# A change to a kernel

A Trainium2 kernel in raw Bass. Each change is traced through the code before it is run; then its result is given, and at the end why.

## The inputs

From the reference program:

~~~python
D_MODEL = 1024
BATCH = 1
SEQ = 512
DEPTH = 1
N_META = 16
HEAD_DIM = 64
SB_HEADS = D_MODEL // (2 * HEAD_DIM)
RW_HEADS = D_MODEL // (2 * HEAD_DIM)
SB_WIDTH = SB_HEADS * HEAD_DIM
RW_WIDTH = RW_HEADS * HEAD_DIM
DECAY_LORA = 64
AAA_LORA = 64
GATE_LORA = 128
RW_SHIFT_WIDTH = 3 * RW_WIDTH + DECAY_LORA + AAA_LORA + GATE_LORA
P_IN = 3 * SB_WIDTH + RW_SHIFT_WIDTH + 2 * D_MODEL
D_FF = -(-8 * D_MODEL // (3 * 256)) * 256
Q_BLOCK = 128
RMS_EPS = 1e-6
GN_EPS = 64e-5
kernel_name = 'hybrid_stickbreak_rwkv7_block'
_drawn_inputs = setup_inputs
def setup_inputs(seed: int = 0) -> dict:
    key = jax.random.key(seed)
    ks = jax.random.split(key, 26)
    nrm = lambda k, shape, s: jax.random.normal(k, shape, jnp.float32) * s
    L = DEPTH
    return {
        'x': nrm(ks[0], (BATCH, SEQ, D_MODEL), 1.0),
        'meta_tokens': nrm(ks[1], (N_META, D_MODEL), 1.0),
        'norm_mix_pre': 1.0 + nrm(ks[2], (L, D_MODEL), 0.05),
        'norm_mix_post': 1.0 + nrm(ks[3], (L, D_MODEL), 0.05),
        'w_in': nrm(ks[4], (L, D_MODEL, P_IN), D_MODEL ** -0.5),
        'rw_shift_mu': jax.random.uniform(ks[5], (L, RW_SHIFT_WIDTH), jnp.float32),
        'rw_decay_up': nrm(ks[6], (L, DECAY_LORA, RW_WIDTH), 0.5 * DECAY_LORA ** -0.5),
        'rw_decay_base': jax.random.uniform(ks[7], (L, RW_WIDTH), jnp.float32, -6.0, -1.0),
        'rw_aaa_up': nrm(ks[8], (L, AAA_LORA, RW_WIDTH), AAA_LORA ** -0.5),
        'rw_aaa_base': nrm(ks[9], (L, RW_WIDTH), 0.1),
        'rw_gate_up': nrm(ks[10], (L, GATE_LORA, RW_WIDTH), GATE_LORA ** -0.5),
        'rw_k_k': 0.85 + nrm(ks[11], (L, RW_WIDTH), 0.1),
        'rw_k_a': 1.0 + nrm(ks[12], (L, RW_WIDTH), 0.1),
        'rw_r_k': nrm(ks[13], (L, RW_HEADS, HEAD_DIM), 0.1),
        'rw_ln_gain': 1.0 + nrm(ks[14], (L, RW_WIDTH), 0.05),
        'rw_ln_bias': nrm(ks[15], (L, RW_WIDTH), 0.02),
        'w_branch_sb': nrm(ks[16], (L, SB_WIDTH, D_MODEL), SB_WIDTH ** -0.5),
        'w_branch_rw': nrm(ks[17], (L, RW_WIDTH, D_MODEL), RW_WIDTH ** -0.5),
        'w_out': nrm(ks[18], (L, D_MODEL, D_MODEL), D_MODEL ** -0.5),
        'norm_ffn_pre': 1.0 + nrm(ks[19], (L, D_MODEL), 0.05),
        'norm_ffn_post': 1.0 + nrm(ks[20], (L, D_MODEL), 0.05),
        'w_ffn_gate': nrm(ks[21], (L, D_MODEL, D_FF), D_MODEL ** -0.5),
        'w_ffn_up': nrm(ks[22], (L, D_MODEL, D_FF), D_MODEL ** -0.5),
        'w_ffn_down': nrm(ks[23], (L, D_FF, D_MODEL), D_FF ** -0.5),
    }
def setup_inputs(seed=0):
    import zlib
    import numpy as np
    out = dict(_drawn_inputs(seed))
    spreads = {}
    factors = {'rw_decay_up': 5.002, 'rw_aaa_base': 2.815, 'rw_ln_bias': 5.548}
    for name, (base, spread) in spreads.items():
        noise = np.random.default_rng([zlib.crc32(name.encode()), seed]).standard_normal(out[name].shape)
        drawn = base * np.exp(spread * noise) if base else spread * noise
        out[name] = __import__('jax').numpy.asarray(drawn.astype(out[name].dtype))
    for name, factor in factors.items():
        out[name] = (out[name] * factor).astype(out[name].dtype)
    return out
~~~

## The kernel

This version passes the check below. Parts that the changes do not touch are left out, as marked.

~~~python
from contextlib import ExitStack
import concourse.bass as bass
from concourse import mybir
F32 = mybir.dt.float32
F32R = mybir.dt.float32r
U8 = mybir.dt.uint8
ALU = mybir.AluOpType
ACT = mybir.ActivationFunctionType
P = 128
D = 1024
SEQ = 512
META = 16
T = META + SEQ
HALF = T // 2
KT = D // P
HD = 64
PAIRS = 4
C = 64
PAD = C - META
NC_ = 1 + SEQ // C
TP = NC_ * C
LEVELS = 6
DFF = 2816
FT = DFF // P
QB = SEQ // P
RMS_EPS = 1e-6
GN_EPS = 64e-5
DEC = 0.6065306597126334
BIG_Z = 40.0
N_ZERO = 9
HIDDEN = -1e30
SQ, SK, SV, RR, RK, RV, XWA, XG, GSB, GRW = 0, 4, 8, 12, 16, 20, 24, 25, 26, 34
V_MU, V_DB, V_AB, V_KK, V_KA, V_RK, V_LG, V_LB = 0, 14, 18, 22, 26, 30, 34, 38
NVEC = 42
K_ID, K_TRI, K_CTRI, K_BLK, K_BDS, K_LE, K_RST = 0, 128, 256, 384, 512, 640, 704
NK = K_RST + T
NB = LEVELS * P
RAW = 4
SPL = 2
BLOCKS = (4, 0, 1, 2, 3)
ORDER = [("xwa", XWA, 0), ("xg", XG, 0)]
# ... lines 42 to 44 left out
N_IN = len(ORDER)
AHEAD = 3
MERGE = []
for _j in range(KT + AHEAD):
    if _j >= AHEAD:
        MERGE += [("branch", _j - AHEAD)]
    if _j < KT:
        MERGE += [("gate_sb", _j), ("gate_rw", _j)]
U_MIX = N_IN
U_OUT = U_MIX + 3 * KT
U_FFN = U_OUT + KT
U_DOWN = U_FFN + 2 * FT
N_UNITS = U_DOWN + FT
N_FFN_LOOP = 2 * FT // RAW
assert U_FFN % SPL == 0 and 2 * FT % RAW == 0 and RAW % SPL == 0
PREP_PE = ["decay", "aaa", "norm"]
PREP_ACT = ["sig", "ksq", "aaa", "inc", "inv", "exc", "rnorm"]
PREP_DVE = ["csum", "max", "recip", "kkn", "a", "bneg", "b", "k_a", "kmod", "rk"]
PREP_POOL = ["csum_x", "kk", "chunk", "r", "k"]
INV_ITEMS = {"B": ([], [], [], ["b0", "b1"]),
# ... lines 65 to 68 left out
SEQ_ITEMS = {"K": ([], [], [], ["k0", "k1", "a0", "a1", "kh", "bh"]),
# ... lines 70 to 74 left out
ATT_ITEMS = {**{f"Q{_j}": ([f"Q{_j}"], [f"z{_j}"], [], [f"m{_j}"] if _j < 4 else []) for _j in range(5)},
# ... lines 76 to 82 left out
ITEMS = {"inv": INV_ITEMS, "seq": SEQ_ITEMS, "att": ATT_ITEMS}
POST_PE = ["mean0", "mean1", "var0", "var1", "gate0", "gate1"]
POST_ACT = ["sq0", "sq1", "sqrt0", "sqrt1", "hi0", "hi1"]
POST_DVE = ["centre0", "centre1", "var0", "recip0", "var1", "recip1"] + \
           ["norm0", "gain0", "norm1", "gain1", "out0", "out1"]
POST_POOL = ["bonus0", "bonus1", "lo0", "lo1"]
# ... lines 89 to 91 left out
TAIL_FFN = ["silu", "act", "hi", "lo"]
TAIL_2 = [f"{s}{b}" for b in range(QB) for s in ("ms", "rec")] + \
         [f"{s}{b}" for b in range(QB) for s in ("z", "res")]
FFN_AT = len(TAIL_1)
LAST_AT = FFN_AT + FT * len(TAIL_FFN)
def after(steps, n, step):
    return n * len(steps) + steps.index(step) + 1
def mixing_order():
# ... lines 100 to 112 left out
    rounds = half * (NC_ - 1) + len(inverse) + 2
    order = [("inv", 0, "B")]
    taken = 0
    for r in range(rounds):
# ... lines 117 to 123 left out
        lots = [[("inv", c, inverse[r - half * c]) for c in range(e, NC_, 2) if 0 <= r - half * c < len(inverse)]
                for e in range(2)] + [seq]
        for i, lot in enumerate(lots):
            order += lot
            upto = (3 * r + i + 1) * len(att) // (3 * rounds)
            order += att[taken:upto]
            taken = upto
    return order
MIXING = mixing_order()
MIX_PE, MIX_ACT, MIX_DVE, MIX_POOL = (
    [(kind, n, step) for kind, n, item in MIXING for step in ITEMS[kind][item][e]] for e in range(4))
def upto(steps, kind, n, step):
    return steps.index((kind, n, step)) + 1
def build(nc, x, meta, w_in, w_sb, w_rw, w_out, w_g, w_u, w_d, decay_up, aaa_up, gate_up,
          vecs, g_mix_pre, g_mix_post, g_ffn_pre, g_ffn_post, kf, kb, out):
    with ExitStack() as ctx:
        def sem(name):
            return ctx.enter_context(nc.semaphore(name))
# ... lines 142 to 144 left out
        def sb(name, shape, dt=F32):
            size = 1
            for n in shape[1:]:
                size *= n
            size *= 1 if dt == U8 else 4
            t = nc.alloc_sbuf_tensor_at(name, shape, dt, offset=cursor[0])
            cursor[0] += (size + 31) // 32 * 32
            assert cursor[0] <= end, (name, cursor[0], end)
            return t
        raw_at = cursor[0]
        raw = [sb(f"w_raw{i}", [P, 1024]) for i in range(RAW)]
        w_hi, w_lo, split_at = [], [], []
        for i in range(SPL):
            split_at.append(cursor[0])
            w_hi.append(sb(f"w_hi{i}", [P, 1024], F32R))
            w_lo.append(sb(f"w_lo{i}", [P, 1024], F32R))
        consts = sb("consts", [P, NK])
        bytes_ = sb("byte_masks", [P, NB], U8)
# ... lines 163 to 171 left out
        reset = consts[:, K_RST:K_RST + T]
        h_hi = sb("h_hi", [P, KT, T], F32R)
        h_lo = sb("h_lo", [P, KT, T], F32R)
        ffn_at = cursor[0]
        qT = sb("qT", [P, PAIRS, SEQ])
# ... lines 177 to 218 left out
        def bd(name):
            return sb(name, [P, PAIRS, P])
        def st(name):
            return sb(name, [P, PAIRS, C])
# ... lines 223 to 230 left out
        NS = 1280 + SEQ
# ... lines 232 to 242 left out
        cursor[0] = mix_at
        mg_hi = sb("merged_hi", [P, KT, SEQ], F32R)
        mg_lo = sb("merged_lo", [P, KT, SEQ], F32R)
        sig_t = [sb(f"sig_t{i}", [P, SEQ]) for i in range(2 * AHEAD)]
        mrg_t = [sb(f"merge_t{i}", [P, SEQ]) for i in range(2)]
# ... lines 248 to 264 left out
        act_at = cursor[0]
        act_hi = sb("act_hi", [P, FT, SEQ], F32R)
        act_lo = sb("act_lo", [P, FT, SEQ], F32R)
        ffn_t = [sb(f"ffn_t{i}", [P, SEQ]) for i in range(2)]
        ffn_u = [sb(f"ffn_u{i}", [P, SEQ]) for i in range(2)]
        cursor[0] = act_at
        ztok = [sb(f"z_tok{b}", [P, D]) for b in range(QB)]
        psum = ctx.enter_context(nc.psum_tensor("psum", [P, 8, 512], F32))
        def bank(b, n=512):
            return psum[:, b, 0:n]
        def both(b):
            return psum[:, b:b + 2, 0:HALF]
        def halves(ap):
            return ap.rearrange("p (a b) -> p a b", a=2)
        def quads(b, n):
            return psum[:, b, 0:PAIRS * n].rearrange("p (q n) -> p q n", q=PAIRS)
# ... lines 281 to 288 left out
        w_hi_done = sem("w_hi_done")
        w_split = sem("w_split")
        w_used = sem("w_used")
        n_sq = sem("norm_sq")
        n_dve = sem("norm_dve")
# ... lines 294 to 316 left out
        gate_out = sem("gate_out")
        mrg_dve = sem("merge_dve")
        mrg_hi = sem("merge_hi")
        tail_sq = sem("tail_sq")
        tail_rs = sem("tail_rs")
        tail_dve = sem("tail_dve")
        f_sig = sem("ffn_sig")
        n_rows = sem("norm_rows_free")
        stored = sem("stored")
        block = ctx.enter_context(nc.Block())
        def tile_of(w, f):
            return w[:, f * P:(f + 1) * P].rearrange("(k p) n -> p k n", p=P)
        def raw3(u, k=KT):
            return raw[u % RAW][:, 0:k * P].rearrange("p (k n) -> p k n", k=k)
        def load_unit(sp, u):
            if u >= RAW:
                sp.wait_ge(w_split, u - RAW + 1)
            if u < U_MIX:
                sp.dma_start(raw3(u), tile_of(w_in, ORDER[u][1])).then_inc(w_in_raw[u % RAW], 16)
            elif u < U_OUT:
                kind, j = MERGE[u - U_MIX]
                if kind == "branch":
                    half = KT // 2
                    sp.dma_start(raw3(u)[:, 0:half], tile_of(w_sb, j)).then_inc(w_in_raw[u % RAW], 16)
                    sp.dma_start(raw3(u)[:, half:KT], tile_of(w_rw, j)).then_inc(w_in_raw[u % RAW], 16)
                else:
                    f = (GSB if kind == "gate_sb" else GRW) + j
                    sp.dma_start(raw3(u), tile_of(w_in, f)).then_inc(w_in_raw[u % RAW], 16)
            elif u < U_FFN:
                k = u - U_OUT
                sp.dma_start(raw[u % RAW][:], w_out[k * P:(k + 1) * P, :]).then_inc(w_in_raw[u % RAW], 16)
            else:
                k = u - U_DOWN
                sp.dma_start(raw[u % RAW][:], w_d[k * P:(k + 1) * P, :]).then_inc(w_in_raw[u % RAW], 16)
        def landed(u):
            n = sum(1 + (U_MIX <= v < U_OUT and MERGE[v - U_MIX][0] == "branch")
                    for v in range(u % RAW, u + 1, RAW))
            return 16 * n
        def hi_unit(act, u):
            act.wait_ge(w_in_raw[u % RAW], landed(u))
            if u >= SPL:
                act.wait_ge(w_used, u - SPL + 1)
            nc.scalar.activation(w_hi[u % SPL][:], raw[u % RAW][:], ACT.Copy).then_inc(w_hi_done, 1)
        def lo_unit(dve, u):
            dve.wait_ge(w_hi_done, u + 1)
            nc.vector.tensor_sub(w_lo[u % SPL][:], raw[u % RAW][:],
                                 w_hi[u % SPL][:].bitcast(F32)).then_inc(w_split, 1)
        def products(u, w0, outs, xh, xl, kts, last=False):
            hi, lo = w_hi[u % SPL], w_lo[u % SPL]
            n = 0
            total = 3 * len(kts)
            for i, k in enumerate(kts):
                for w, xs in ((hi, xh), (hi, xl), (lo, xh)):
                    for o, (c0, c1) in outs:
                        mm = nc.tensor.matmul(o, w[:, (w0 + i) * P:(w0 + i + 1) * P], xs[:, k, c0:c1],
                                              start=(n == 0), stop=(n == total - 1))
                    n += 1
            return mm
        WIDTH = [SEQ - P * j for j in range(QB)] + [SEQ]
        OFF = [sum(WIDTH[:j]) for j in range(QB + 1)]
        KEYS = [(META + P * j, P) for j in range(QB)] + [(0, META)]
        PART = (slice(0, NS // 2), slice(NS // 2, NS))
        I0, I1 = (0, 2), (1, 3)
        S0, S1 = 4, 5
        CBANK, QBANK = 6, 7
        def cols(c):
            return slice(c * C, (c + 1) * C)
        def top(ap, h):
            return ap[h * C:(h + 1) * C, :, h * C:(h + 1) * C]
        def y_of(p):
            return ar[:, 0, p, C:TP]
        @block.sync
        def _(sp):
# ... lines 390 to 401 left out
            for u in range(2, U_FFN):
                if u == U_OUT + RAW:
                    sp.wait_ge(w_used, U_OUT)
                    for i, g in enumerate((g_mix_post, g_ffn_pre, g_ffn_post)):
                        sp.dma_start(grows[:, i, :], g.to_broadcast([P, D])).then_inc(rows_in, 16)
                    sp.dma_start(resid[:], x.rearrange("(b p) d -> p b d", p=P)).then_inc(resid_in, 16)
# ... lines 408 to 410 left out
            with sp.Fori(0, N_FFN_LOOP) as i:
                for s in range(RAW):
                    sp.wait_ge(w_split, i * RAW + (U_FFN + s - RAW + 1))
                    f = i * (RAW // 2) + s // 2
                    w = (w_g, w_u)[s % 2]
                    sl = (U_FFN + s) % RAW
                    sp.dma_start(raw[sl][:, :].rearrange("p (k n) -> p k n", k=KT),
                                 w.rearrange("(k p) n -> p k n", p=P)[:, :, bass.ds(f * P, P)]
                                 ).then_inc(w_in_raw[sl], 16)
            for u in range(U_DOWN, N_UNITS):
                load_unit(sp, u)
            for b in range(QB):
                sp.wait_ge(tail_dve, LAST_AT + TAIL_2.index(f"res{b}") + 1)
                sp.dma_start(out[b * P:(b + 1) * P, :], resid[:, b, :]).then_inc(stored, 16)
            sp.wait_ge(stored, 16 * QB)
        @block.gpsimd
        def _(pool):
# ... lines 428 to 435 left out
            for p in range(PAIRS):
# ... lines 437 to 441 left out
                pool.wait_ge(shifted, 2 + 3 * p + 2)
                g.tensor_scalar(kkn[:], kp[p % 2][:], vcol[:, V_KK + p:V_KK + p + 1], None,
                                ALU.mult).then_inc(prep_pool, 1)
                pool.wait_ge(prep_act, after(PREP_ACT, p, "inc"))
# ... lines 446 to 456 left out
            g.memset(zs[0][:, OFF[4]:NS], 0.0).then_inc(mix_zero, 1)
            pool.wait_ge(w_used, N_IN)
            g.memset(zs[1][:, OFF[4]:NS], 0.0).then_inc(mix_zero, 1)
            pool.wait_ge(mix_zero, N_ZERO)
# ... lines 461 to 494 left out
            for r in range(PAIRS // 2):
# ... lines 496 to 499 left out
                for q in range(2):
                    pool.wait_ge(post_act, after(POST_ACT, r, f"hi{q}"))
                    p = 2 * r + q
                    g.tensor_sub(orw_lo[:, p, :], yo[q][:], orw_hi[:, p, :].bitcast(F32)).then_inc(post_pool, 1)
        def late_items():
            gates = [m for m in MERGE if m[0] != "branch"][:2 * AHEAD]
            it = iter(range(2 * AHEAD))
            items = [("osb", 0)]
            for r in range(2):
                items += [("mean", r), ("unit", next(it)), ("var", r), ("unit", next(it)), ("gate", r),
                          ("unit", next(it))]
            return items + [("unit", i) for i in range(2 * AHEAD, len(MERGE))]
        LATE = late_items()
        def gate_no(i):
            kind, j = MERGE[i]
            return 2 * j + (kind == "gate_rw")
        def norm_cols(b):
            return (0, META) if b == 4 else (META + P * b, P)
        @block.scalar
        def _(act):
            s_ = nc.scalar
            def norm_hi(n, width, c0):
                for h in range(2):
                    act.wait_ge(n_tp, n + h + 1)
                    s_.activation(h_hi[:, 4 * h:4 * h + 4, c0:c0 + width], quads((n + h) % 4, width),
                                  ACT.Copy).then_inc(n_hi, 1)
            def square(i):
                b = BLOCKS[i]
                n = META if b == 4 else P
                act.wait_ge(x_in[b], 16)
                s_.activation(xn[b][0:n, :], xb[b][0:n, :], ACT.Square,
                              accum_out=small[0:n, b:b + 1]).then_inc(n_sq, 1)
            def root(i):
                b = BLOCKS[i]
                act.wait_ge(n_dve, 2 * i + 3)
                s_.activation(small[:, 24 + b:25 + b], small[:, 16 + b:17 + b], ACT.Sqrt).then_inc(n_rs, 1)
# ... lines 536 to 549 left out
            n_shift = 0
            for u, (kind, f, p) in enumerate(ORDER):
                act.wait_ge(w_used, u + 1)
                if u == 0:
                    act.wait_ge(edge, 9)
# ... lines 555 to 566 left out
                else:
                    s_.activation(qT[:, p, :], bank(2 * (u % 2)), ACT.Copy, scale=HD ** -0.5).then_inc(in_out, 1)
                if u + 2 != U_MIX + 1:
                    hi_unit(act, u + 2)
# ... lines 571 to 660 left out
            for kind, i in LATE:
# ... lines 662 to 678 left out
                if kind == "unit":
                    u = U_MIX + i
                    what, j = MERGE[i]
                    act.wait_ge(w_used, u + 1)
                    if what == "branch":
                        hi_unit(act, u + 2)
                        act.wait_ge(mrg_dve, 4 * j + 3)
                        s_.activation(mg_hi[:, j, :], mrg_t[0][:], ACT.Copy).then_inc(mrg_hi, 1)
                    else:
                        n = gate_no(i)
                        if j >= AHEAD:
                            act.wait_ge(mrg_dve, 4 * (j - AHEAD) + 2)
                        s_.activation(sig_t[n % (2 * AHEAD)][:], bank(n % 2), ACT.Sigmoid).then_inc(gate_out, 1)
                        hi_unit(act, u + 2)
            for k in range(KT):
                hi_unit(act, U_OUT + k + 2)
            def tail_squares(n):
                for b in range(QB):
                    s_.activation(ztok[b][:], psum[:, 2 * b:2 * b + 2, :], ACT.Square,
                                  accum_out=small[:, b:b + 1]).then_inc(tail_sq, 1)
            act.wait_ge(w_used, U_FFN)
            tail_squares(0)
            for b in range(QB):
                act.wait_ge(tail_dve, TAIL_1.index(f"rec{b}") + 1)
                s_.activation(small[:, 24 + b:25 + b], small[:, 16 + b:17 + b], ACT.Sqrt).then_inc(tail_rs, 1)
            for b in range(QB):
                act.wait_ge(tail_dve, TAIL_1.index(f"res{b}") + 1)
                s_.activation(ztok[b][:], resid[:, b, :], ACT.Square,
                              accum_out=small[:, b:b + 1]).then_inc(tail_sq, 1)
            for b in range(QB):
                act.wait_ge(tail_dve, TAIL_1.index(f"rec_f{b}") + 1)
                s_.activation(small[:, 24 + b:25 + b], small[:, 16 + b:17 + b], ACT.Sqrt).then_inc(tail_rs, 1)
            for b in range(QB):
                norm_hi(10 + 2 * b, P, P * b)
            with act.Fori(0, N_FFN_LOOP) as i:
                for s in range(RAW):
                    u0 = U_FFN + s
                    act.wait_ge(w_used, i * RAW + (u0 + 1))
                    if s % 2 == 0:
                        t = s // 2
                        act.wait_ge(tail_dve, i * (2 * len(TAIL_FFN)) + (FFN_AT + (t - 2) * len(TAIL_FFN) + 1))
                        s_.activation(ffn_t[t][:], bank(2 * t), ACT.Sigmoid).then_inc(f_sig, 1)
                    v = u0 + 2
                    act.wait_ge(w_in_raw[v % RAW], i * 16 + landed(v))
                    s_.activation(w_hi[v % SPL][:], raw[v % RAW][:], ACT.Copy).then_inc(w_hi_done, 1)
            for k in range(2, FT):
                hi_unit(act, U_DOWN + k)
            act.wait_ge(w_used, N_UNITS)
            tail_squares(1)
            for b in range(QB):
                act.wait_ge(tail_dve, LAST_AT + TAIL_2.index(f"rec{b}") + 1)
                s_.activation(small[:, 24 + b:25 + b], small[:, 16 + b:17 + b], ACT.Sqrt).then_inc(tail_rs, 1)
        @block.vector
        def _(dve):
            v_ = nc.vector
            def norm_lo(n, width, c0):
                for h in range(2):
                    dve.wait_ge(n_hi, n + h + 1)
                    v_.tensor_sub(h_lo[:, 4 * h:4 * h + 4, c0:c0 + width], quads((n + h) % 4, width),
                                  h_hi[:, 4 * h:4 * h + 4, c0:c0 + width].bitcast(F32)).then_inc(n_lo, 1)
            def mean(i):
                b = BLOCKS[i]
                dve.wait_ge(n_sq, i + 1)
                v_.tensor_scalar(small[:, 8 + b:9 + b], small[:, b:b + 1], 1.0 / D, RMS_EPS,
                                 ALU.mult, ALU.add).then_inc(n_dve, 1)
                dve.wait_ge(n_dve, 2 * i + 2)
                v_.reciprocal(small[:, 16 + b:17 + b], small[:, 8 + b:9 + b]).then_inc(n_dve, 1)
            v_.memset(small[:, 0:6], 1.0).then_inc(n_dve, 1)
            mean(0)
            for i, b in enumerate(BLOCKS):
                n = META if b == 4 else P
                if i + 1 < len(BLOCKS):
# ... lines 751 to 766 left out
            n_shift = 0
            for u, (kind, f, p) in enumerate(ORDER):
                if kind in ("xwa", "xg", "r", "k", "v"):
                    st = stage[n_shift % 3]
# ... lines 771 to 796 left out
                if q in range(PAIRS) and step == 1:
                    dve.wait_ge(prep_pe, after(PREP_PE, q, "norm"))
                    v_.tensor_scalar(halves(ksq[:]), both(4), 1e-24, None, ALU.max).then_inc(prep_dve, 1)
                    dve.wait_ge(prep_dve, after(PREP_DVE, q, "max"))
                    v_.reciprocal(rnorm[:], ksq[:]).then_inc(prep_dve, 1)
# ... lines 802 to 820 left out
            dve.wait_ge(mix_zero, N_ZERO)
            dve.wait_ge(w_split, U_MIX + 1)
            v_.tensor_copy(tri_r[:], consts[:, K_TRI:K_TRI + 2 * P]).then_inc(tri_ok, 1)
            def pairs_of(ap):
                return ap.unsqueeze(1).to_broadcast([P, PAIRS, ap.shape[1]])
            def twice(ap):
                return ap.unsqueeze(2).to_broadcast([P, PAIRS, 2, C])
            def bd4(ap):
                return ap.rearrange("p q (h n) -> p q h n", h=2)
            def mask4(ap):
                return ap.rearrange("p (h n) -> p h n", h=2).unsqueeze(1).to_broadcast([P, PAIRS, 2, C])
            for kind, n, s in MIXING:
# ... lines 833 to 862 left out
                if kind == "att" and s == "M":
# ... lines 864 to 867 left out
                    for i in (1, 0):
                        v_.tensor_scalar(sp_[:, PART[i]], zs[h % 2][:, PART[i]], BIG_Z, None,
                                         ALU.min).then_inc(mix_dve, 1)
                if kind == "att" and s[0] == "L":
# ... lines 872 to 874 left out
                if kind == "att" and s[0] == "H":
                    part = PART[int(s[1])]
                    dve.wait_ge(mix_dve, upto(MIX_DVE, "att", h, f"max{s[1]}"))
                    v_.tensor_copy(sp_hi[:, part], sp_[:, part]).then_inc(mix_dve, 1)
                    dve.wait_ge(mix_dve, upto(MIX_DVE, "att", h, f"hi{s[1]}"))
                    v_.tensor_sub(sp_lo[:, part], sp_[:, part], sp_hi[:, part].bitcast(F32)).then_inc(mix_dve, 1)
                if kind == "att" and s[0] == "C":
# ... lines 882 to 887 left out
            for kind, i in LATE:
                if kind == "osb":
                    lo_unit(dve, U_MIX + 1)
                if kind == "mean":
                    for q in range(2):
                        dve.wait_ge(post_pe, after(POST_PE, i, f"mean{q}"))
                        y = y_of(2 * i + q)
                        v_.scalar_tensor_tensor(y, bank(4 + q), -1.0 / HD, y, ALU.mult, ALU.add).then_inc(post_dve, 1)
                if kind == "var":
                    for q in range(2):
                        dve.wait_ge(post_pe, after(POST_PE, i, f"var{q}"))
                        if i:
                            dve.wait_ge(post_act, after(POST_ACT, i - 1, f"sqrt{q}"))
                        v_.tensor_scalar(yvar[q][:], bank(6 + q), 1.0 / HD, GN_EPS, ALU.mult, ALU.add).then_inc(post_dve, 1)
                        dve.wait_ge(post_dve, after(POST_DVE, i, f"var{q}"))
                        v_.reciprocal(yrec[q][:], yvar[q][:]).then_inc(post_dve, 1)
                if kind == "gate":
# ... lines 905 to 912 left out
                    for q in range(2):
                        p = 2 * i + q
                        dve.wait_ge(post_pool, after(POST_POOL, i, f"bonus{q}"))
                        dve.wait_ge(post_pe, after(POST_PE, i, f"gate{q}"))
                        v_.tensor_mul(yo[q][:], bank(4 + q), y_of(p)).then_inc(post_dve, 1)
                if kind == "unit":
                    u = U_MIX + i
                    what, j = MERGE[i]
                    lo_unit(dve, u + 2)
                    if what == "branch":
                        n = 2 * j
                        dve.wait_ge(w_used, u + 1)
                        dve.wait_ge(gate_out, n + 2)
                        if j:
                            dve.wait_ge(mrg_dve, 4 * j)
                        b = 2 + 2 * (j % 2)
                        v_.tensor_mul(mrg_t[0][:], bank(b), sig_t[n % (2 * AHEAD)][:]).then_inc(mrg_dve, 1)
                        v_.tensor_mul(mrg_t[1][:], bank(b + 1), sig_t[(n + 1) % (2 * AHEAD)][:]).then_inc(mrg_dve, 1)
                        dve.wait_ge(mrg_dve, 4 * j + 2)
                        v_.tensor_add(mrg_t[0][:], mrg_t[0][:], mrg_t[1][:]).then_inc(mrg_dve, 1)
                        dve.wait_ge(mrg_hi, j + 1)
                        v_.tensor_sub(mg_lo[:, j, :], mrg_t[0][:], mg_hi[:, j, :].bitcast(F32)).then_inc(mrg_dve, 1)
            for k in range(KT):
                lo_unit(dve, U_OUT + k + 2)
            def mean_square(at, steps, b, name, squares):
                dve.wait_ge(tail_sq, squares)
                v_.tensor_scalar(small[:, 8 + b:9 + b], small[:, b:b + 1], 1.0 / D, RMS_EPS,
                                 ALU.mult, ALU.add).then_inc(tail_dve, 1)
                dve.wait_ge(tail_dve, at + steps.index(f"ms{name}{b}") + 1)
                v_.reciprocal(small[:, 16 + b:17 + b], small[:, 8 + b:9 + b]).then_inc(tail_dve, 1)
            def add_normed(at, steps, b, row, roots):
                dve.wait_ge(tail_rs, roots)
                v_.scalar_tensor_tensor(ztok[b][:].rearrange("p (a n) -> p a n", a=2), psum[:, 2 * b:2 * b + 2, :],
                                        small[:, 24 + b:25 + b], grows[:, row, :].rearrange("p (a n) -> p a n", a=2),
                                        ALU.mult, ALU.mult).then_inc(tail_dve, 1)
                dve.wait_ge(tail_dve, at + steps.index(f"z{b}") + 1)
                v_.tensor_add(resid[:, b, :], resid[:, b, :], ztok[b][:]).then_inc(tail_dve, 1)
            for b in range(QB):
                mean_square(0, TAIL_1, b, "", b + 1)
# ... lines 952 to 957 left out
            for b in range(QB):
                dve.wait_ge(tail_rs, QB + b + 1)
                v_.scalar_tensor_tensor(ztok[b][:], resid[:, b, :], small[:, 24 + b:25 + b],
                                        grows[:, 1, :], ALU.mult, ALU.mult).then_inc(tail_dve, 1)
            for b in range(QB):
                norm_lo(10 + 2 * b, P, P * b)
            with dve.Fori(0, N_FFN_LOOP) as i:
                per = 2 * len(TAIL_FFN)
                for s in range(RAW):
                    u0 = U_FFN + s
                    v = u0 + 2
                    dve.wait_ge(w_hi_done, i * RAW + (v + 1))
                    v_.tensor_sub(w_lo[v % SPL][:], raw[v % RAW][:], w_hi[v % SPL][:].bitcast(F32)).then_inc(w_split, 1)
                    if s % 2 == 1:
                        t = s // 2
                        at = FFN_AT + t * len(TAIL_FFN)
                        dve.wait_ge(f_sig, i * 2 + (t + 1))
                        v_.tensor_mul(ffn_t[t][:], bank(2 * t), ffn_t[t][:]).then_inc(tail_dve, 1)
                        dve.wait_ge(tail_dve, i * per + (at + 1))
                        v_.tensor_mul(ffn_u[t][:], bank(2 * t + 1), ffn_t[t][:]).then_inc(tail_dve, 1)
                        dve.wait_ge(tail_dve, i * per + (at + 2))
                        tile = i * 2 + t
                        v_.tensor_scalar(act_hi[:, bass.ds(tile, 1), :], ffn_u[t][:].unsqueeze(1), 1.0, None,
                                         ALU.mult).then_inc(tail_dve, 1)
                        dve.wait_ge(tail_dve, i * per + (at + 3))
                        v_.tensor_tensor(act_lo[:, bass.ds(tile, 1), :], ffn_u[t][:].unsqueeze(1),
                                         act_hi[:, bass.ds(tile, 1), :].bitcast(F32),
                                         ALU.subtract).then_inc(tail_dve, 1)
            for k in range(2, FT):
                lo_unit(dve, U_DOWN + k)
            for b in range(QB):
                mean_square(LAST_AT, TAIL_2, b, "", 2 * QB + b + 1)
            for b in range(QB):
                add_normed(LAST_AT, TAIL_2, b, 2, 2 * QB + b + 1)
        @block.tensor
        def _(pe):
            t_ = nc.tensor
            def norm_transpose(n, src, width):
                for h in range(2):
                    if n + h >= 4:
                        pe.wait_ge(n_lo, n + h - 3)
                    for k in range(4):
                        f = (4 * h + k) * P
                        mm = t_.transpose(quads((n + h) % 4, width)[:, k, :], src[0:width, f:f + P],
                                          ident[0:width, 0:width])
                    mm.then_inc(n_tp, 1)
            pe.wait_ge(ident_in, 16)
            for i, b in enumerate(BLOCKS):
                pe.wait_ge(n_x, i + 1)
                norm_transpose(2 * i, xn[b][:, :], META if b == 4 else P)
            pe.wait_ge(vec_in, 16)
            t_.transpose(psum[:, 7, 0:NVEC], vrow[:], ident[0:NVEC, 0:NVEC]).then_inc(vec_tp, 1)
            pe.wait_ge(n_lo, 10)
            pe.wait_ge(vec_ok, 2)
            for u, (kind, f, p) in enumerate(ORDER):
                pe.wait_ge(w_split, u + 1)
                if u >= 2:
                    pe.wait_ge(in_out, u - 1)
                b = 2 * (u % 2)
                if kind == "sq":
                    outs = [(bank(b), (META, T))]
                else:
                    outs = [(bank(b, HALF), (0, HALF)), (bank(b + 1, HALF), (HALF, T))]
                products(u, 0, outs, h_hi, h_lo, range(KT)).then_inc(w_used, 1)
                q, step = divmod(u - 5, 4)
                hv = ((0, HALF), (HALF, T))
                if u == 2:
                    pe.wait_ge(const_in, 16 * 5)
                if q in range(PAIRS) and step == 0:
                    pe.wait_ge(lora_act, 1)
                    if q:
                        pe.wait_ge(prep_dve, after(PREP_DVE, q - 1, "max"))
                    for i, (c0, c1) in enumerate(hv):
                        mm = t_.matmul(bank(4 + i, HALF), lora[0:64, q * P:q * P + P], twx[0:64, c0:c1], start=True, stop=True)
                    mm.then_inc(prep_pe, 1)
                if q - 1 in range(PAIRS) and step == 0:
                    pe.wait_ge(prep_dve, after(PREP_DVE, q - 1, "rk"))
                    for i, (c0, c1) in enumerate(hv):
                        mm = t_.matmul(bank(6 + i, HALF), blk, rkp[:, c0:c1], start=True, stop=True)
                    mm.then_inc(bonus_pe, 1)
                if q in range(PAIRS) and step == 1:
                    if q:
                        pe.wait_ge(bonus_dve, q)
                    pe.wait_ge(shifted, 1)
                    for i, (c0, c1) in enumerate(hv):
                        mm = t_.matmul(bank(6 + i, HALF), lora[64:P, q * P:q * P + P], twx[64:P, c0:c1], start=True, stop=True)
                    mm.then_inc(prep_pe, 1)
                    pe.wait_ge(prep_act, after(PREP_ACT, q, "ksq"))
                    for i, (c0, c1) in enumerate(hv):
                        mm = t_.matmul(bank(4 + i, HALF), blk, ksq[:, c0:c1], start=True, stop=True)
                    mm.then_inc(prep_pe, 1)
                if 19 <= u < 23:
                    o = u - 19
# ... lines 1051 to 1055 left out
                    for b4 in range(QB):
                        t_.transpose(quads(4, P)[:, b4, :], vst[o % 2][:, META + P * b4:META + P * b4 + P], ident)
                    t_.transpose(psum[0:META, 5, 0:P], vst[o % 2][:, 0:META], ident).then_inc(v_tp, 1)
            pe.wait_ge(in_out, N_IN)
            pe.wait_ge(v_out, 2 * PAIRS)
# ... lines 1061 to 1063 left out
            def pairs(outs, terms):
                for p in range(PAIRS):
                    for i, (w, m) in enumerate(terms):
                        mm = t_.matmul(outs[:, p, :], w(p), m(p), start=(i == 0), stop=(i == len(terms) - 1))
                return mm
            def whole(t):
                return lambda p: t[:, p, :]
            LAST = LEVELS - 1
            pe.wait_ge(tri_ok, 1)
            for kind, n, s in MIXING:
                c = h = n
                e = c % 2
                at_c = lambda t: lambda p: t[:, p, cols(c)]
                a_and_r = lambda p: ar[:, :, p, cols(c)]
                if kind == "inv" and s == "A":
                    pe.wait_ge(mix_pool, upto(MIX_POOL, "inv", c, "b1"))
# ... lines 1080 to 1082 left out
                if kind == "inv" and s[0] == "R":
                    pe.wait_ge(mix_dve, upto(MIX_DVE, "inv", c, f"xt{s[1]}"))
                    for p in range(PAIRS):
                        mm = t_.transpose(quads(I1[e], P)[:, p, :], xt_bd[c % 3][:, p, :], ident)
                    mm.then_inc(mix_pe, 1)
                if kind == "inv" and s[0] == "W":
                    j = int(s[1])
# ... lines 1090 to 1096 left out
                if kind == "seq" and s in ("F", "T"):
                    if s == "F":
# ... lines 1099 to 1103 left out
                        if c:
                            pe.wait_ge(mix_dve, upto(MIX_DVE, "seq", c - 1, "s"))
                        turns = ((bt, S1),)
                    else:
                        pe.wait_ge(mix_dve, upto(MIX_DVE, "seq", c, "ark"))
                        turns = ((kt, S0), (vv, S1))
                    for src, bnk in turns:
                        if src is vv:
                            pe.wait_ge(mix_act, upto(MIX_ACT, "seq", c, "bh1"))
                        for p in range(PAIRS):
                            mm = t_.transpose(quads(bnk, P)[0:C, p, :], src[:, p, cols(c)], ident)
                        mm.then_inc(mix_pe, 1)
                if kind == "seq" and s == "Z":
                    pe.wait_ge(mix_act, upto(MIX_ACT, "seq", c, "kh1"))
# ... lines 1118 to 1123 left out
                if kind == "seq" and s == "S":
                    pe.wait_ge(mix_act, upto(MIX_ACT, "seq", c, "sa"))
                    r_c = lambda p: ar[:, 1, p, cols(c)]
                    pairs(quads(S0, C), [(whole(s_bd), r_c), (whole(v_bd), whole(ark)),
                                         (whole(sa_bd), whole(arb[c % 3]))]).then_inc(mix_pe, 1)
                    pairs(quads(S1, P), [(whole(bh_bd), whole(sa_bd)), (whole(kh_bd), whole(v_bd))]).then_inc(mix_pe, 1)
                if kind == "att":
                    hp, hr = h // 2, h % 2
                    rows = slice(hr * HD, (hr + 1) * HD)
                    if s[0] == "Q":
# ... lines 1134 to 1139 left out
                        elif h:
                            pe.wait_ge(mix_act, upto(MIX_ACT, "att", 0, "z4"))
                        t_.matmul(psum[0:kn, QBANK, 0:WIDTH[j]], kT[rows, hp, k0:k0 + kn],
                                  qT[rows, hp, SEQ - WIDTH[j]:SEQ], start=True, stop=True).then_inc(mix_pe, 1)
                    if s[0] == "C":
                        j = int(s[1])
                        ones_times = lambda rows, w, at, i, start, stop: [
                            t_.matmul(psum[0:rows, CBANK, SEQ - WIDTH[i]:SEQ], tri_r[0:rows, at:at + w],
                                      part[0:rows, OFF[i]:OFF[i] + WIDTH[i]], start=start and part is sp_hi,
                                      stop=stop and part is not sp_hi, skip_group_check=True)
                            for part in (sp_hi, sp_lo)][-1]
                        if j == 3:
                            pe.wait_ge(mix_dve, upto(MIX_DVE, "att", h, "lo1"))
                        else:
                            i = 0 if j == 4 else j + 1
                            pe.wait_ge(mix_dve, upto(MIX_DVE, "att", h, f"s{i}"))
                            ones_times(P, P, P, i, False, False)
                        kn = KEYS[j][1]
                        ones_times(kn, kn, 0, j, j == 3, j == 4).then_inc(mix_pe, 1)
                    if s == "O":
                        ps = psum[rows, QBANK, :]
                        z_h = zs[h % 2]
                        pe.wait_ge(mix_act, upto(MIX_ACT, "att", h, "wm"))
                        vc = slice(h * HD, (h + 1) * HD)
                        t_.matmul(ps, vmeta[:, vc], z_h[0:META, OFF[4]:NS], start=True, stop=False)
                        for j in range(QB):
                            mm = t_.matmul(ps[:, SEQ - WIDTH[j]:SEQ], vtok[:, j, vc], z_h[:, OFF[j]:OFF[j] + WIDTH[j]],
                                           start=False, stop=(j == QB - 1))
                        mm.then_inc(mix_pe, 1)
            for kind, i in LATE:
                if kind == "osb":
                    pe.wait_ge(mix_act, len(MIX_ACT))
                    pe.wait_ge(mix_dve, len(MIX_DVE))
                if kind == "mean":
                    for q in range(2):
                        if i:
                            pe.wait_ge(post_dve, after(POST_DVE, i - 1, f"out{q}"))
                        t_.matmul(bank(4 + q), blk, y_of(2 * i + q), start=True, stop=True).then_inc(post_pe, 1)
                if kind == "var":
                    for q in range(2):
                        pe.wait_ge(post_act, after(POST_ACT, i, f"sq{q}"))
                        t_.matmul(bank(6 + q), blk, ysq[q][:], start=True, stop=True).then_inc(post_pe, 1)
                if kind == "gate":
                    for q in range(2):
                        pe.wait_ge(post_dve, after(POST_DVE, i, f"centre{q}"))
                        f0 = (2 * i + q) * P
                        t_.matmul(bank(4 + q), gup[:, f0:f0 + P], sg[:, META:T], start=True, stop=True).then_inc(post_pe, 1)
                if kind == "unit":
                    u = U_MIX + i
                    what, j = MERGE[i]
                    pe.wait_ge(w_split, u + 1)
                    if what == "branch":
                        if j == 0:
                            pe.wait_ge(osb_l, 1)
                            pe.wait_ge(post_dve, 2 * len(POST_DVE))
                            pe.wait_ge(post_pool, 2 * len(POST_POOL))
                        if j >= 2:
                            pe.wait_ge(mrg_dve, 4 * (j - 2) + 2)
                        b = 2 + 2 * (j % 2)
                        products(u, 0, [(bank(b), (0, SEQ))], osb_hi, osb_lo, range(PAIRS))
                        products(u, PAIRS, [(bank(b + 1), (0, SEQ))], orw_hi, orw_lo, range(PAIRS)).then_inc(w_used, 1)
                    else:
                        n = gate_no(i)
                        if n >= 2:
                            pe.wait_ge(gate_out, n - 1)
                        products(u, 0, [(bank(n % 2), (META, T))], h_hi, h_lo, range(KT)).then_inc(w_used, 1)
            def token_major(u0, n, hi, lo):
                for k in range(n):
                    u = u0 + k
                    pe.wait_ge(w_split, u + 1)
                    passes = ((hi, w_hi[u % SPL]), (hi, w_lo[u % SPL]), (lo, w_hi[u % SPL]))
                    for b in range(QB):
                        for i, (xs, w) in enumerate(passes):
                            for h in range(2):
                                mm = t_.matmul(bank(2 * b + h), xs[:, k, P * b:P * b + P], w[:, 512 * h:512 * h + 512],
                                               start=(k == 0 and i == 0), stop=(k == n - 1 and i == 2))
                    mm.then_inc(w_used, 1)
            pe.wait_ge(mrg_dve, 4 * KT)
            pe.wait_ge(gate_out, 2 * KT)
            token_major(U_OUT, KT, mg_hi, mg_lo)
            for b in range(QB):
                pe.wait_ge(tail_dve, TAIL_1.index(f"xn{b}") + 1)
                norm_transpose(10 + 2 * b, ztok[b][:, :], P)
            pe.wait_ge(n_lo, 18)
            with pe.Fori(0, N_FFN_LOOP) as i:
                per = 2 * len(TAIL_FFN)
                for s in range(RAW):
                    u = U_FFN + s
                    t = s // 2
                    pe.wait_ge(w_split, i * RAW + (u + 1))
                    step = 1 + s % 2
                    pe.wait_ge(tail_dve, i * per + (FFN_AT + (t - 2) * len(TAIL_FFN) + step))
                    products(u, 0, [(bank(s), (0, SEQ))], h_hi, h_lo, range(KT)).then_inc(w_used, 1)
            pe.wait_ge(tail_dve, LAST_AT)
            token_major(U_DOWN, FT, act_hi, act_lo)
def tables():
    import numpy as np
    i = np.arange(P)
    row, col = i[:, None], i[None, :]
    f = np.zeros((P, NK), np.float32)
    f[:, K_ID:K_ID + P] = row == col
    f[:, K_TRI:K_TRI + P] = row >= col
    f[:, K_CTRI:K_CTRI + P] = row < col
    head = row // C == col // C
    f[:, K_BLK:K_BLK + P] = head
    f[:, K_BDS:K_BDS + P] = head & (row < col)
    s, t = i[:, None] % C, np.arange(C)[None, :]
    f[:, K_LE:K_LE + C] = s <= t
    f[:, K_RST:K_RST + T] = (np.arange(T)[None, :] + PAD) % C != 0
    b = np.zeros((P, NB), np.float32)
    for j in range(LEVELS):
        def joins(t, s):
            return (t >> (j + 1) == s >> (j + 1)) & (t >> j & 1 == 1) & (s >> j & 1 == 0)
        b[:, j * P:(j + 1) * P] = head & joins(col % C, row % C)
    return f, b
def kernel(**inputs):
    import numpy as np
    import concourse.bacc as bacc
    from concourse.bass_utils import run_bass_kernel_spmd
    a = {k: np.ascontiguousarray(v) for k, v in inputs.items()}
    vecs = np.concatenate([a[k].reshape(-1, P) for k in (
        "rw_shift_mu", "rw_decay_base", "rw_aaa_base", "rw_k_k", "rw_k_a", "rw_r_k", "rw_ln_gain", "rw_ln_bias")])
    kf, kb = tables()
    arrays = {
        "x": a["x"][0], "meta": a["meta_tokens"], "w_in": a["w_in"][0], "w_sb": a["w_branch_sb"][0],
        "w_rw": a["w_branch_rw"][0], "w_out": a["w_out"][0], "w_g": a["w_ffn_gate"][0],
        "w_u": a["w_ffn_up"][0], "w_d": a["w_ffn_down"][0], "decay_up": a["rw_decay_up"][0],
        "aaa_up": a["rw_aaa_up"][0], "gate_up": a["rw_gate_up"][0], "vecs": vecs,
        "g_mix_pre": a["norm_mix_pre"], "g_mix_post": a["norm_mix_post"],
        "g_ffn_pre": a["norm_ffn_pre"], "g_ffn_post": a["norm_ffn_post"], "kf": kf, "kb": kb,
    }
    nc = bacc.Bacc("TRN2", target_bir_lowering=False, num_devices=1)
    args = [nc.dram_tensor(f"in_{n}", v.shape, mybir.dt.from_np(v.dtype), kind="ExternalInput").ap()
            for n, v in arrays.items()]
    out = nc.dram_tensor("out", (SEQ, D), F32, kind="ExternalOutput").ap()
    build(nc, *args, out)
    r = run_bass_kernel_spmd(nc, [{f"in_{n}": np.ascontiguousarray(v) for n, v in arrays.items()}], core_ids=[0])
    return r.results[0]["out"].reshape(1, SEQ, D)
~~~

## The check

Each version is built for the chip and then run in the instruction-level simulator with its race detector on. The run must end, and the outputs must be finite and agree with the reference within bounds. A version can fail by a data race, a semaphore race, a deadlock, NaN or inf, wrong values, a read of memory that it has not written, or a refusal by the build. The simulator fills memory that was never written with NaN and refuses most reads of bytes that still belong to an earlier tile.

## Change 1, to the kernel above

~~~diff
--- before.py
+++ after.py
@@ -1203,20 +1203,25 @@
                         if n >= 2:
                             pe.wait_ge(gate_out, n - 1)
                         products(u, 0, [(bank(n % 2), (META, T))], h_hi, h_lo, range(KT)).then_inc(w_used, 1)
-            def token_major(u0, n, hi, lo):
+            def token_major(u0, n, hi, lo, order=range(QB), before=lambda k, b: None):
                 for k in range(n):
                     u = u0 + k
                     pe.wait_ge(w_split, u + 1)
                     passes = ((hi, w_hi[u % SPL]), (hi, w_lo[u % SPL]), (lo, w_hi[u % SPL]))
-                    for b in range(QB):
+                    for b in order:
+                        before(k, b)
                         for i, (xs, w) in enumerate(passes):
                             for h in range(2):
                                 mm = t_.matmul(bank(2 * b + h), xs[:, k, P * b:P * b + P], w[:, 512 * h:512 * h + 512],
                                                start=(k == 0 and i == 0), stop=(k == n - 1 and i == 2))
                     mm.then_inc(w_used, 1)
-            pe.wait_ge(mrg_dve, 4 * KT)
+            def merged(k, b):
+                if b == 3:
+                    pe.wait_ge(mrg_dve, 4 * (k + 1))
+                if k == 0 and b == 2:
+                    pe.wait_ge(mrg_dve, 4 * KT - 2)
             pe.wait_ge(gate_out, 2 * KT)
-            token_major(U_OUT, KT, mg_hi, mg_lo)
+            token_major(U_OUT, KT, mg_hi, mg_lo, (3, 0, 1, 2), merged)
             for b in range(QB):
                 pe.wait_ge(tail_dve, TAIL_1.index(f"xn{b}") + 1)
                 norm_transpose(10 + 2 * b, ztok[b][:, :], P)
~~~

### Trace

1. The diff, hunk by hunk.
   - `token_major` gains `order=range(QB)` and `before`, a callback run ahead of each `(k, b)` group.
   - The block loop becomes `for b in order`. Bank indices `2*b+h`, slices and start/stop flags keep their form.
   - `pe.wait_ge(mrg_dve, 4 * KT)`, i.e. 32, is removed.
   - `merged(k, b)` is added: at b == 3 it waits for `mrg_dve` 4(k+1), and at k == 0, b == 2 for 4*8-2 = 30.
   - The U_OUT call passes `(3, 0, 1, 2)` and `merged`. The U_DOWN call keeps the defaults.

2. The defaults. `token_major(U_DOWN, FT, act_hi, act_lo)` iterates b = 0..3 and the lambda does nothing, so it issues exactly what it issued before, behind `pe.wait_ge(tail_dve, LAST_AT)`.

3. What `mrg_dve` counts. Branch j makes four increments on DVE:
   - 4j+1 is the multiply reading `bank(b)`.
   - 4j+2 is the multiply reading `bank(b + 1)`.
   - 4j+3 is the add.
   - 4j+4 is the subtract writing `mg_lo[:, j, :]`.

   The last comes after `dve.wait_ge(mrg_hi, j + 1)`, so 4(j+1) also implies that ACT wrote `mg_hi[:, j, :]`.

4. Are the operands ready in each k? With b == 3 first, k=0 waits 4, k=1 waits 8, k=4 waits 20 and k=7 waits 32. Each covers `xs[:, k, ...]` for both hi and lo, and the other three blocks of the same k come later on PE. `w_hi` and `w_lo` sit behind `w_split` u+1, whose DVE subtract follows `w_hi_done`. The operand side is ordered by `pe.wait_ge(mrg_dve, 4 * (k + 1))`.

5. Is the release of the weight slots intact? `mm.then_inc(w_used, 1)` now hangs on the last matmul of b=2. The Trainium skill's TensorE page says matmuls complete in program order, so this increment still stands for all 24 matmuls of that k.

6. The removed wait also protected PSUM. The first writes at k=0 have to be checked per bank, against the last reader.
   - b=3, banks 6 and 7: the last late use is `t_.matmul(bank(6 + q), blk, ysq[q][:])`, read by the DVE `yvar` operation. PE passed `pe.wait_ge(post_dve, 2 * len(POST_DVE))` at branch 0, which covers those reads.
   - b=0, banks 0 and 1: the gates use `bank(n % 2)`, read by ACT's Sigmoid. `pe.wait_ge(gate_out, 2 * KT)` requires all 16.
   - b=2, banks 4 and 5: odd branches use b = 2 + 2*1 = 4. Branch 7's multiplies end at 4*7+2 = 30, which is exactly the new wait.
   - b=1, banks 2 and 3: even branches use them, the last being j=6. Its multiplies end at 4*6+2 = 26.

7. Which wait gives 26 before b=1? In `(3, 0, 1, 2)`, b=1 precedes b=2, so the wait for 30 has not yet been executed by PE. At (k=0, b=3) the wait is only for 4. At b=0 and b=1 `merged` does nothing. The preceding PE unit is branch 7, whose `pe.wait_ge(mrg_dve, 4 * (j - 2) + 2)` is 4*5+2 = 22. So the largest `mrg_dve` value PE has required is 22, four short.

8. Could `w_split` supply the order instead? MERGE has 24 entries: six gates (0..5), then five triples of branch, gate, gate (6..20), then branches 5, 6 and 7 at indices 21, 22 and 23. For k=0, PE waits `w_split` >= U_OUT+1, made by `lo_unit` of unit U_OUT = U_MIX+24. DVE issues that as `lo_unit(dve, u + 2)` at i=22. In the code it stands before branch 6's `v_.tensor_mul(mrg_t[0][:], bank(b), ...)` and `bank(b + 1)`. Its completion therefore says nothing about those reads. Only count U_OUT+2, made at i=23 after branch 6's chain, would imply them, and PE asks for that at k=1.

9. Could another semaphore close it? `gate_out` reaches 16 at gate index 20, before branch 6. `w_used` orders PE ahead of DVE, the other way round. ACT's `hi_unit` for U_OUT needs `w_used` U_OUT-1, which is branch 6's completion on PE, not DVE's reads. No chain leads from the branch 6 multiplies to PE's b=1 matmuls.

10. The schedule by hand. PE finishes branch 6 in banks 2 and 3, so `w_used` = U_MIX+23, and runs branch 7 into banks 4 and 5. ACT splits unit U_OUT. DVE raises `w_split` to U_OUT+1, then goes on to multiply out of banks 2 and 3. PE may now run 6 matmuls into banks 6/7, 6 into banks 0/1, then `matmul(bank(2), ..., start=True)` and `matmul(bank(3), ...)`. If DVE lags, its multiplies read overwritten sums. In the usual timing, branch 7's 24 matmuls and the 12 others probably outlast DVE's two multiplies, so the values may come out right; yet elapsed time is not an order. The Trainium skill's PSUM page asks for a semaphore guard by bank and quadrant, and says that a TensorE write beside a VectorE read of one bank and quadrant is a collision.

11. Does the finer waiting deadlock? The wait for 30 at k=0 needs DVE's branch 7 multiplies, which need `w_used` U_OUT (already made) and `lo_unit` U_OUT+1. Its `hi_unit` needs `w_used` U_OUT too. The wait for 32 at k=7 needs ACT's `mg_hi` copy of j=7, issued before ACT's loop over U_OUT+2. Every producer can advance without the waiting matmul.

12. Do the accumulation groups survive? Each bank gets one `start` at k=0, i=0 and one `stop` at k=7, i=2, and the order of b does not mix banks. Readers wait for `w_used` U_FFN.

13. Weighing. Operands, slot release, the other three bank pairs and liveness close. One pair does not: DVE's branch 6 reads of banks 2 and 3 against PE's first b=1 writes, where 26 is needed and 22 is guaranteed. A detector that follows semaphores should report it on any schedule; one that looked only at overlap in time could miss it. The forecast is a data race on PSUM banks 2 and 3.

Verdict before the run: it fails with a data race (chance of passing: 6 in 100).

### Result

The version failed with a data race.

~~~text
PsumBankConflict: PSUM bank conflict (core 0): PE WRITE(psum) and the earlier DVE READ(psum) both use PSUM bank 2, partitions 0-31, and nothing orders them: the earlier instruction is DVE instruction #434 and engine PE is only synchronized with DVE instructions through #433.
Prior Instruction I-2815 : DVE TensorTensor wait:S[merge_dve]>=24 out=[dt.float32@merge_t0_150_set:[[512, 128], [1, 512]]] in=[dt.float32@psum_set+1024:[[4096, 128], [1, 512]], dt.float32@sig_t0_144_set:[[512, 128], [1, 512]]] op=AluOpType.mult  update:S[merge_dve]++1
Current Instruction I-6658 :  PE Matmult out=[dt.float32@psum_set+1024:[[4096, 128], [1, 512]]] in=[dt.float32r@w_hi0_53_set:[[1024, 128], [1, 512]], dt.float32r@merged_hi_142_set+128:[[4096, 128], [1, 128]]] start_tensor_calc=True stop_tensor_calc=False tile_size=(128, 128) tile_position=(0, 0) 
~~~

## Trying a fix

Step 7 found this: DVE's prior TensorTensor, waiting on merge_dve 24, is branch 6's first multiply; PE's Matmult into bank 2 is k=0, b=1, with only 22 guaranteed. `merged` must require 26 there, since the second multiply reads bank 3.

~~~diff
--- before.py
+++ after.py
@@ -1219,4 +1219,6 @@
                 if b == 3:
                     pe.wait_ge(mrg_dve, 4 * (k + 1))
+                if k == 0 and b == 1:
+                    pe.wait_ge(mrg_dve, 4 * (KT - 1) - 2)
                 if k == 0 and b == 2:
                     pe.wait_ge(mrg_dve, 4 * KT - 2)
~~~

The wait for 4 * 7 - 2 = 26 puts both branch 6 multiplies before the first writes to banks 2 and 3. Increment 27 follows DVE's own wait for 26, so the count should raise no semaphore race. Those multiplies need only branch 6 on PE and earlier gates, so no cycle appears. Banks 0, 1 and 4 to 7 keep their waits; a fault hidden behind this one in left-out code is the remaining risk. Chance of passing: 93 in 100.

The patched version passed the check.

It was not run on a chip. The wait for 26 cures the fault. The change keeps its block order and its early start; block 1's start now follows both branch 6 multiplies.

The cause's "only 22 guaranteed" is false: `w_split` guarantees 24. The forecast's "need only branch 6 on PE and earlier gates" is false too: `dve.wait_ge(mrg_dve, 4 * j)` and `lo_unit` also rest on ACT.

## Why change 1 failed

Before the change, `pe.wait_ge(mrg_dve, 4 * KT)` held PE for all 32 increments, so every branch multiply had read its bank before block 1 wrote.

The deciding rule, from the Trainium skill's PSUM page and the message, is that two engines on one bank and quadrant must be ordered. That page reports a hardware error and wrong reads on a collision, so a chip could show both if the accesses met; the failing version was not run on one.

The trace in hindsight. The forecast was right. Step 7 decided it: block 1 is issued before the wait for 30, and branch 7's direct wait gives only 22. Step 8 rightly placed the `w_split` increment ahead of branch 6's multiplies, which fits the message's "only synchronized with DVE instructions through #433".

One false number stands in step 13: "26 is needed and 22 is guaranteed". `w_split` U_OUT+1 follows branch 5's subtract on DVE, so PE is ordered through `mrg_dve` 24. The gap is 2 for bank 3 and 1 for bank 2, and the race remains. The failing run bears out step 9 for bank 2. It did not test the liveness in step 11; the patched version, with the other waits of the change in place, ran to its end.

To carry over. When one full wait before a matmul sequence is split into per-block waits, list for each block's PSUM banks the last access by another engine and its semaphore count. Then check that a wait for that count, or a chain through other semaphores, orders that access before the block's first write in the new issue order.
